# A change to a kernel

A Trainium2 kernel in Tile. Each change is traced through the code before it is run; then its result is given, and at the end why.

## The inputs

From the reference program:

~~~python
D_MODEL = 1024
BATCH = 1
SEQ = 1024
DEPTH = 1
DEC_BATCH = 1
DEC_SEQ = 32
PAST_LEN = 128
CHUNK = 64
MIX_WIDTH = D_MODEL
SB_WIDTH = MIX_WIDTH // 2
SB_HEADS = 8
SB_HEAD_DIM = SB_WIDTH // SB_HEADS
SB_BLOCK = 128
SB_SCALE = SB_HEAD_DIM ** -0.5
GLA_WIDTH = MIX_WIDTH - SB_WIDTH
GLA_HEADS = 4
GLA_KEY_WIDTH = GLA_WIDTH // 2
GLA_HEAD_K = GLA_KEY_WIDTH // GLA_HEADS
GLA_HEAD_V = GLA_WIDTH // GLA_HEADS
GLA_SCALE = GLA_HEAD_K ** -0.5
GATE_RANK = 16
GATE_TAU = 16.0
D_FF = ((8 * D_MODEL // 3 + 127) // 128) * 128
IN_WIDTH = 3 * SB_WIDTH + 2 * GLA_KEY_WIDTH + 2 * GLA_WIDTH + GATE_RANK
EPS = 1e-6
kernel_name = 'hymba_stickbreak_gla_macaron_stream_step'
_drawn_inputs = setup_inputs
def setup_inputs(seed: int = 0) -> dict:
    key = jax.random.key(seed)
    ks = jax.random.split(key, 32)
    def nrm(k, shape, scale):
        return jax.random.normal(k, shape, jnp.float32) * scale
    def gain(k, n):
        return 1.0 + nrm(k, (DEPTH, n), 0.05)
    return {
        'x_prompt': nrm(ks[0], (BATCH, SEQ, D_MODEL), 1.0),
        'x_sample': nrm(ks[1], (DEC_BATCH, DEC_SEQ, D_MODEL), 1.0),
        'cache_sb_k': nrm(ks[2], (DEPTH, DEC_BATCH, PAST_LEN, SB_HEADS, SB_HEAD_DIM), 1.0),
        'cache_sb_v': nrm(ks[3], (DEPTH, DEC_BATCH, PAST_LEN, SB_HEADS, SB_HEAD_DIM), 1.0),
        'state_gla': nrm(ks[4], (DEPTH, DEC_BATCH, GLA_HEADS, GLA_HEAD_K, GLA_HEAD_V), 0.5),
        'g_ffn1': gain(ks[5], D_MODEL),
        'w_ffn1_gate': nrm(ks[6], (DEPTH, D_MODEL, D_FF), D_MODEL ** -0.5),
        'w_ffn1_up': nrm(ks[7], (DEPTH, D_MODEL, D_FF), D_MODEL ** -0.5),
        'w_ffn1_down': nrm(ks[8], (DEPTH, D_FF, D_MODEL), D_FF ** -0.5),
        'g_mix': gain(ks[9], D_MODEL),
        'w_in': nrm(ks[10], (DEPTH, D_MODEL, IN_WIDTH), D_MODEL ** -0.5),
        'w_gate_up': nrm(ks[11], (DEPTH, GATE_RANK, GLA_KEY_WIDTH), GATE_RANK ** -0.5),
        'b_gate': nrm(ks[12], (DEPTH, GLA_KEY_WIDTH), 0.1),
        'g_q': gain(ks[13], SB_HEAD_DIM),
        'g_k': gain(ks[14], SB_HEAD_DIM),
        'g_sb_out': gain(ks[15], SB_HEAD_DIM),
        'g_gla_out': gain(ks[16], GLA_HEAD_V),
        'w_out': nrm(ks[17], (DEPTH, MIX_WIDTH, D_MODEL), MIX_WIDTH ** -0.5),
        'g_ffn2': gain(ks[18], D_MODEL),
        'w_ffn2_gate': nrm(ks[19], (DEPTH, D_MODEL, D_FF), D_MODEL ** -0.5),
        'w_ffn2_up': nrm(ks[20], (DEPTH, D_MODEL, D_FF), D_MODEL ** -0.5),
        'w_ffn2_down': nrm(ks[21], (DEPTH, D_FF, D_MODEL), D_FF ** -0.5),
        'g_final': gain(ks[22], D_MODEL),
    }
def setup_inputs(seed=0):
    import zlib
    import numpy as np
    out = dict(_drawn_inputs(seed))
    spreads = {}
    factors = {'g_q': 4.388, 'g_gla_out': 3.283, 'g_ffn2': 3.679}
    for name, (base, spread) in spreads.items():
        noise = np.random.default_rng([zlib.crc32(name.encode()), seed]).standard_normal(out[name].shape)
        drawn = base * np.exp(spread * noise) if base else spread * noise
        out[name] = __import__('jax').numpy.asarray(drawn.astype(out[name].dtype))
    for name, factor in factors.items():
        out[name] = (out[name] * factor).astype(out[name].dtype)
    return out
~~~

## The kernel

This version passes the check below. Parts that the changes do not touch are left out, as marked.

~~~python
from contextlib import ExitStack
import numpy as np
import concourse.bass as bass
import concourse.tile as tile
from concourse import mybir
F32 = mybir.dt.float32
F32R = mybir.dt.float32r
AF = mybir.ActivationFunctionType
ALU = mybir.AluOpType
PSUM = bass.MemoryType.PSUM
P = 128
D = 1024
KT = 8
FT = 22
SEQ = 1024
DEC = 32
PAST = 128
NB = SEQ // P
NR = SEQ + DEC
CW = 352
# ... lines 21 to 28 left out
        self.S, self.now, self.at = S, 0, {}
# ... lines 30 to 59 left out
        self.S, self.jobs, self.bufs = S, jobs, bufs
# ... lines 61 to 71 left out
def split_to(S, hi, lo, src, pool=False):
# ... lines 73 to 84 left out
    nc.vector.scalar_tensor_tensor(t, v, S.eps, t, op0=ALU.add, op1=ALU.mult)
    nc.vector.scalar_tensor_tensor(y, t, -3.0, y, op0=ALU.add, op1=ALU.mult)
def norm_stat(S, cols, last=False):
# ... lines 88 to 90 left out
    st = S.ps.tile([P, CW], F32, name="st", tag="acc")[:, :n]
# ... lines 92 to 100 left out
    nc.tensor.matmul(st, S.ones_d, acc, start=True, stop=not last)
    if last:
        nc.tensor.matmul(st, S.ones_d, sq, start=False, stop=True)
    y, t = new("rs_y", "rsy", 1), new("rs_t", "rst", 1)
    nc.scalar.activation(y, st, AF.Abs_reciprocal_sqrt, bias=S.eps)
# ... lines 106 to 110 left out
    nc.vector.scalar_tensor_tensor(t, st, S.eps, t, op0=ALU.add, op1=ALU.mult)
# ... lines 112 to 121 left out
SW = 264
HALF = 2 * SW
# ... lines 124 to 137 left out
class Halves:
    def __init__(self, S, g, pe):
        self.S, self.g, self.pe = S, g, pe
        self.acc, self.st, self.y = {}, {}, {}
    def square(self, j, d):
        S, nc = self.S, self.S.nc
        x = S.x[d][:, ss(j)]
        if d == 0:
            if j in self.pe:
                self.st[j] = S.ps.tile([P, 2, 512], F32, name="st", tag="acc")[:, 0, :SW]
# ... lines 148 to 157 left out
    def rms(self, j):
        S, nc = self.S, self.S.nc
        if j in self.pe:
            st = self.st[j]
        else:
            st = S.ps.tile([P, 2, 512], F32, name="st", tag="acc")[:, 0, :SW]
# ... lines 164 to 168 left out
        nc.scalar.activation(y, st, AF.Abs_reciprocal_sqrt, bias=S.eps)
# ... lines 170 to 172 left out
        S, nc = self.S, self.S.nc
# ... lines 174 to 180 left out
        S, nc = self.S, self.S.nc
# ... lines 182 to 198 left out
class Rows:
    BLOCKS = [(0, P, 0, 0), (P, P, 0, 1), (2 * P, P, 1, 0), (3 * P, P, 1, 1), (4 * P, P, 1, 2), (5 * P, P, 2, 0), (6 * P, P, 2, 1)]
# ... lines 201 to 203 left out
        self.S, self.src = S, src
        self.at = [pool.tile([P, D], F32, name=f"rows{n}") for n in range(len(self.BLOCKS))]
# ... lines 206 to 208 left out
    def load(self, *blocks):
        for n in blocks:
            r0, rows, _, _ = self.BLOCKS[n]
            self.S.nc.sync.dma_start(self.at[n][:rows], self.src[r0 : r0 + rows])
    def total(self, n, vector=False):
        nc = self.S.nc
        _, rows, g, c = self.BLOCKS[n]
# ... lines 216 to 221 left out
        S, nc, n = self.S, self.S.nc, 3 if g < 2 else 2
# ... lines 223 to 232 left out
    def turn(self, j, bank):
        S = self.S
        for b, n in enumerate(self.QUARTERS[j]):
            _, _, g, c = self.BLOCKS[n]
            rows = P if b < 2 else SW - 2 * P + 8 * j
# ... lines 238 to 241 left out
        self.S = S
        self.src = [wg[0], wu[0], wg[1], wu[1]]
        self.raw, self.w, self.ps = {}, {}, {}
    def load(self, i):
        S = self.S
# ... lines 247 to 250 left out
        S, nc = self.S, self.S.nc
# ... lines 252 to 262 left out
        S = self.S
# ... lines 264 to 274 left out
        S, nc = self.S, self.S.nc
# ... lines 276 to 285 left out
        S = self.S
# ... lines 287 to 289 left out
        S, nc = self.S, self.S.nc
# ... lines 291 to 305 left out
class Step:
    def __init__(self, S, w, i, gate):
        self.S, self.src, self.i, self.gate = S, (w[2 * i], w[2 * i + 1]), i, gate
# ... lines 309 to 312 left out
        S = self.S
# ... lines 314 to 322 left out
        S, nc = self.S, self.S.nc
# ... lines 324 to 348 left out
    def product(self, p):
        S, nc = self.S, self.S.nc
        wn, bn, role = PRODUCTS[p]
        fresh = role not in self.acc
# ... lines 353 to 363 left out
    def after(self, p):
        S, nc = self.S, self.S.nc
        A = {r: t[:, :, :SW] for r, t in self.acc.items()}
        two = lambda t: t.rearrange("p (s n) -> p s n", s=2)
# ... lines 368 to 388 left out
    def out(self, q, u, ps):
        S, nc = self.S, self.S.nc
        two = lambda t: t.rearrange("p (s n) -> p s n", s=2)
# ... lines 392 to 429 left out
        S = self.S
        S.n_kept = getattr(S, "n_kept", 0) + 1
# ... lines 432 to 451 left out
def first_pair(S, H, R, done, op, steps):
# ... lines 453 to 456 left out
    ahead = Ahead()
# ... lines 458 to 552 left out
def gate_up(S, H, op, steps, among, between, tail, xd, chores, R=None):
# ... lines 554 to 556 left out
    E = mybir.EngineType
# ... lines 558 to 564 left out
    for j in range(4) if R is None else ():
        for n, i in enumerate((0, 1, 2, 3) if j < 3 else (0, 2, 1, 3)):
# ... lines 567 to 590 left out
    for t in range(N):
        for n, p in enumerate(ORDER if t else FIRST):
# ... lines 593 to 609 left out
            if t == N - 1:
                tail(p, xd)
# ... lines 612 to 614 left out
PLAIN = (0, 1, 18, 19, 20, 21)
SPLIT = (18, 19)
class DownStep:
    def __init__(self, D, g, m):
        self.D, self.S, self.g, self.m = D, D.S, g, m
        self.odd = m % 2
    def first(self, raw, k):
        S, nc = self.S, self.S.nc
# ... lines 623 to 635 left out
        S, nc = self.S, self.S.nc
# ... lines 637 to 645 left out
    def emit(self, between):
        S, nc = self.S, self.S.nc
# ... lines 648 to 651 left out
        for n, p in enumerate(ORDER):
            wn, bn, role = PRODUCTS[p]
            fresh = role not in acc
            if fresh:
                acc[role] = S.ps.tile([P, 2, 512], F32, name="pd_" + role, tag="acc")
            t, w = acc[role], self.W[wn]
            for s in range(2):
                for k in range(2):
                    b = self.D.part(self.g, n, k)
                    for i, (u, v) in enumerate(((0, 0), (0, 1), (1, 0))):
                        nc.tensor.matmul(
                            t[:, s, :SW], w[:, u, k * P : k * P + P], b[:, v, ss(s)],
                            start=fresh and k == 0 and i == 0, stop=k == 1 and i == 2, skip_group_check=not fresh,
                        )
            ps = t[:, :, :SW]
            if p == 1:
                c1 = new("s1")
                nc.scalar.activation(c1, ps, AF.Copy, scale=0.5)
# ... lines 670 to 681 left out
class Down:
    def __init__(self, S, wd, done=None):
        self.S, self.src, self.done = S, wd, done
# ... lines 685 to 691 left out
        self.tiles = S.h[:4] + S.XX[:2]
# ... lines 693 to 697 left out
    def load_part(self, g, n):
        for k, i in enumerate(PAIRS[g]):
            self.S.nc.sync.dma_start(self.part(g, n, k).bitcast(F32), self.S.parts[i - 1, n])
# ... lines 701 to 727 left out
    def strassen(self, xd):
        S = self.S
        last = len(PAIRS) - 1
        todo = [(lambda n=n: self.plain_tile(n)) for n in range(12)]
        at = {}
        for n, fn in enumerate(todo):
            at[12 + n // 4, n % 4 * 2] = fn
        for j, key in enumerate(((13, 1), (15, 0), (15, 1), (15, 2), (15, 3))):
            at[key] = lambda j=j: self.plain_slab(j)
        E = mybir.EngineType
        with S.tc.manual_schedule(engines={E.PE, E.DVE, E.Activation, E.Pool, E.SP}):
            for i, st in enumerate(self.steps):
                def between(n):
# ... lines 741 to 752 left out
                    if st.g < last and n % 2 == 0 and 4 * (n // 2) + st.m < 7:
                        self.load_part(st.g + 1, 4 * (n // 2) + st.m)
# ... lines 755 to 757 left out
                st.emit(between)
# ... lines 759 to 763 left out
        S = self.S
# ... lines 765 to 771 left out
    def plain_slab(self, j):
        S = self.S
# ... lines 774 to 781 left out
        self.ws.append(w)
    def plain(self, after, cols):
        S, nc = self.S, self.S.nc
        n = len(PLAIN)
        for c, r in enumerate(cols):
            for d in range(KT):
                pd = S.ps.tile([P, CW], F32, name="pd", tag="acc")[:, : r.stop - r.start]
# ... lines 789 to 796 left out
def run(items, filler=()):
    total, cost = sum(w for w, _ in items), sum(c for c, _ in filler)
    filler = list(filler)
    done = spent = n = 0
    for w, fn in items:
# ... lines 802 to 809 left out
def proj(S, src, cb, load=load_halves):
    nc = S.nc
    hold = {}
    def one(c, k):
        def go():
            if "w" not in hold:
                hold["w"] = load(S, src, S.wp, "w")
            if k == 0:
                hold[c] = S.ps.tile([P, CW], F32, name="pj", tag="acc")
            mm3(nc, hold[c], hold["w"], slice(k * P, k * P + P), S.h[k], cs(c), k == 0, k == KT - 1)
            if k == KT - 1:
                cb(c, hold.pop(c))
        return 3, go
# ... lines 823 to 825 left out
def rsqrt_now(S, st, groups):
# ... lines 827 to 830 left out
    nc.vector.tensor_copy(v[:, : n - groups], st[:, : n - groups])
    nc.vector.tensor_copy(v[:DEC, n - groups :], st[:DEC, n - groups : n])
# ... lines 833 to 839 left out
def rsqrt(S, st, groups):
# ... lines 841 to 844 left out
    nc.vector.tensor_scalar_add(v[:, : n - groups], st[:, : n - groups], EPS)
    nc.vector.tensor_scalar_add(v[:DEC, n - groups :], st[:DEC, n - groups : n], EPS)
# ... lines 847 to 849 left out
def means(S, sq, ones, groups, put, root=None):
    nc = S.nc
    hold = {}
    def some(b0):
        def go():
            if b0 == 0:
                hold["sq"] = sq()
                hold["st"] = S.pst.tile([P, CW], F32, name="st", tag="st")
            for b in range(b0, b0 + 3):
                n = P if b < NB else DEC
                out = hold["st"][:n, groups * b : groups * b + groups]
                nc.tensor.matmul(out, hold["sq"][:, b * P : b * P + n], ones[:, :: P // groups], start=True, stop=True)
            if b0 == 6:
                put((root or rsqrt)(S, hold["st"], groups))
        return 2, go
    return [some(b0) for b0 in (0, 3, 6)]
def spread_in(items, at, step, more):
    for n, x in enumerate(more):
        items.insert(at + n * (step + 1), x)
class Norm:
    def __init__(self, S, t, ones, groups, g):
        self.S, self.t, self.ones, self.groups, self.g = S, t, ones, groups, g
    def stat(self, now=False):
        S = self.S
# ... lines 874 to 877 left out
        def put(r):
            self.r = r
            if self.groups > 1:
                f = P // self.groups
                wide = lambda t, r: (t.rearrange("p b (g f) -> p b g f", f=f), r.unsqueeze(3).broadcast_to([*r.shape, f]))
                spread = lambda t, r: S.nc.gpsimd.tensor_copy(*wide(t, r))
                if now:
                    spread = lambda t, r: S.nc.scalar.activation(*wide(t, r), AF.Copy, scale=-0.5)
                big = S.nbuf[1] if S.nbuf else S.big.tile([P, SEQ], F32, name="nR", tag="b")
                self.r = big[:, :SEQ].rearrange("p (b f) -> p b f", f=P)
                self.last = S.tmp.tile([DEC, 1, P], F32, name="nL", tag="nL", bufs=1)
                spread(self.r, r[:, :NB])
                spread(self.last, r[:DEC, NB:])
        return means(S, square, self.ones, self.groups, put, rsqrt_now if now else None)
    def apply(self):
        return [(2, lambda b0=b0, nb=nb: self.some(b0, nb)) for b0, nb in ((0, 4), (4, 4), (NB, 1))]
    def some(self, b0, nb):
        S, nc, t = self.S, self.S.nc, self.t
        ps = S.ptr.tile([P, 4, P], F32, name="tr", tag="tr")
        rows = P if b0 < NB else DEC
        for b in range(nb):
            if self.groups == 1:
                r = self.r[:rows, b0 + b].broadcast_to([rows, P])
            else:
                r = self.r[:, b0 + b] if b0 < NB else self.last[:, 0]
            nc.tensor.transpose(ps[:, b, :rows], r, S.ident[:rows, :rows])
        w = nb * P if b0 < NB else DEC
        tb = t[:, b0 * P : b0 * P + w]
        nc.vector.scalar_tensor_tensor(tb, tb, self.g, ps.rearrange("p b t -> p (b t)")[:, :w], op0=ALU.mult, op1=ALU.mult)
def square_buf(S):
    return S.nbuf[0] if S.nbuf else S.big.tile([P, NR], F32, name="sqb", tag="f", bufs=2)
def rows_of(S, src, put):
    nc = S.nc
    def four(b0):
        def go():
            ps = S.ptr.tile([P, 4, P], F32, name="tr", tag="tr")
            for b in range(4):
                nc.tensor.transpose(ps[:, b], src()[:, (b0 + b) * P : (b0 + b + 1) * P], S.ident)
            put(b0, P, ps)
        return 3, go
    def last():
        ps = S.ptr.tile([P, 4, P], F32, name="tr", tag="tr")
        nc.tensor.transpose(ps[:DEC, 0], src()[:, SEQ:NR], S.ident)
        put(NB, DEC, ps[:DEC, 0:1])
    return [four(0), four(4), (1, last)]
HS = [slice(0, 64), slice(64, 128)]
def gla_lowrank(S, A, G):
# ... lines 925 to 930 left out
    def one(c):
        def go():
            ps = S.ps.tile([P, CW], F32, name="plr", tag="acc")
            for k in range(KT):
                for a in range(2):
                    nc.tensor.matmul(ps[:32], w[:, k], S.h[k][:, a, cs(c)], start=(k == 0 and a == 0), stop=(k == KT - 1 and a == 1))
            nc.scalar.activation(G.lr[:, cs(c)], ps[:32], AF.Copy)
        return 16, go
    return [one(c) for c in range(NCH)]
def gla_qk(S, A, hp):
    nc = S.nc
    qg, kg = S.x[4 + 2 * hp], S.x[5 + 2 * hp]
    win, load = (A["win2"], load_halves) if hp else (A["win"], load_split)
    q = proj(S, win[12 + hp], lambda c, ps: nc.scalar.activation(qg[:, cs(c)], ps, AF.Copy, scale=0.125), load)
    k = proj(S, win[14 + hp], lambda c, ps: nc.vector.tensor_copy(kg[:, cs(c)], ps), load)
    return q, k
def gla_v(S, A, hp, vs):
    nc = S.nc
    def put(h):
        def cb(c, ps):
            if c == 0:
                vs.append(S.stage.tile([P, NR], F32, name="vs", tag="kf" if h == 0 else "vf"))
            nc.scalar.activation(vs[h][:, cs(c)], ps, AF.Copy)
        return cb
    return [proj(S, A["win2"][16 + 2 * hp + h], put(h)) for h in range(2)]
def gla_items(S, A, G, hp, vs):
    nc = S.nc
    qg, kg = S.x[4 + 2 * hp], S.x[5 + 2 * hp]
    E = lambda name: G.e.tile([P, NR], F32, name=name, tag="E")
    items = []
    T = Ctx()
    T.X = {}
    def logits(c):
        def go():
            if c == 0:
                T.B = G.one.tile([P, NR], F32, name="B", tag="B")
                T.a = E("absl")
            ps = S.pst.tile([P, CW], F32, name="plg", tag="st")
            nc.tensor.matmul(ps, G.wgu[:, hp * P : hp * P + P], G.lr[:, cs(c)], start=True, stop=True)
            nc.scalar.activation(T.a[:, cs(c)], ps, AF.Abs, bias=G.bg[:, hp : hp + 1])
            nc.vector.tensor_scalar(T.B[:, cs(c)], ps, G.bg[:, hp : hp + 1], 0.0, op0=ALU.add, op1=ALU.min)
            if c == NCH - 1:
                nc.scalar.activation(T.a, T.a, AF.Exp, scale=-1.0)
                nc.scalar.activation(T.a, T.a, AF.Ln, bias=1.0)
                nc.vector.tensor_sub(T.B, T.B, T.a)
                nc.vector.tensor_tensor_scan(T.B, G.reset, T.B, 0.0, op0=ALU.mult, op1=ALU.add)
                T.M = {6: level_operand(6), 5: level_operand(5)}
        return go
    def clear():
        T.AT = [G.one.tile([P, NB + 1, P], F32, name=f"AT{h}", tag=f"AT{h}") for h in range(2)]
        for h in range(2):
            nc.gpsimd.memset(T.AT[h], 0.0)
    blk = lambda t, n, half: t[:, :n].rearrange("p (b two h) -> p b two h", two=2, h=half)
    def level_operand(lv):
        half = 1 << lv
        n = SEQ if lv >= 5 else NR
        M = E("M")
        b4, m4, q4, k4 = (blk(t, n, half) for t in (T.B, M, qg, kg))
        ref = b4[:, :, 0, half - 1 : half].broadcast_to([P, n // (2 * half), half])
        nc.vector.tensor_sub(m4[:, :, 1], b4[:, :, 1], ref)
        nc.vector.tensor_sub(m4[:, :, 0], ref, b4[:, :, 0])
        nc.scalar.activation(M[:, :n], M[:, :n], AF.Exp, scale=1.0 / 16)
        nc.vector.tensor_mul(m4[:, :, 0], m4[:, :, 0], k4[:, :, 0])
        nc.vector.tensor_mul(m4[:, :, 1], m4[:, :, 1], q4[:, :, 1])
        return M
    def ahead(lv):
        if lv >= 0:
# ... lines 998 to 1033 stand in the diff
        mask = G.masks[:rows, mask, :w]
        if lv is not None:
# ... lines 1036 to 1053 stand in the diff
                elif lv == 3:
                    products(1)
                else:
                    products(0)
                    carry()
        return go
    def products(lv):
        pr = E("pr")
        n = NR
        if lv is None:
            nc.vector.tensor_mul(pr, qg, kg)
        elif lv == 1:
            m4 = blk(T.M[1], NR, 2)
            for i in range(2):
                o = pr[:, i * NR // 2 : (i + 1) * NR // 2].rearrange("p (b t) -> p b t", t=2)
                nc.vector.tensor_mul(o, m4[:, :, 1], m4[:, :, 0, i : i + 1].broadcast_to([P, NR // 4, 2]))
        else:
            n = NR // 2
            b4, q4, k4 = (blk(t, NR, 1) for t in (T.B, qg, kg))
            o = pr[:, :n].unsqueeze(2)
            nc.vector.tensor_sub(o, b4[:, :, 1], b4[:, :, 0])
            nc.scalar.activation(pr[:, :n], pr[:, :n], AF.Exp, scale=1.0 / 16)
            nc.vector.tensor_mul(o, o, q4[:, :, 1])
            nc.vector.tensor_mul(o, o, k4[:, :, 0])
        T.X[lv] = []
        for h in range(2):
            x = G.e.tile([P, NR], F32R, name="X", tag="E")
            split_to(S, x[HS[h], :n], x[HS[1 - h], :n], pr[HS[h], :n])
            T.X[lv].append(x)
    def sums(lv, h, c0, n, b0, nb, mask):
        def go():
            ps = S.pz.tile([P, 512], F32, name="sm", tag="z")
            nc.tensor.matmul(ps[:, :n], G.ones, T.X[lv][h][:, c0 : c0 + n], start=True, stop=True)
            rows = P if b0 < NB else DEC
            src = ps[:rows, :n].rearrange("p (b t) -> p b t", b=nb)
            if lv is not None:
                src = src.rearrange("p b (g t) -> p b g t", t=1 << lv)
            put(h, b0, nb, lv, mask, src)
        return n / 384, go
    def last_levels(lv):
        if lv is None:
            cols = [(0, 512, 0, 4, 6), (512, 512, 4, 4, 6), (SEQ, DEC, NB, 1, 6)]
        else:
            cols = [(i * 528 + c, n, b0, nb, i + lv) for i in range(1 + lv) for c, n, b0, nb in ((0, 512, 0, 8), (512, 16, NB, 1))]
        return [sums(lv, h, *c) for h in range(2) for c in cols]
    def carry():
        qe, kb = E("qe"), E("kb")
        T.qe, T.kb = qe, kb
        for n0, n1, w in ((0, SEQ, P), (SEQ, NR, DEC)):
            bv = T.B[:, n0:n1].rearrange("p (b t) -> p b t", t=w)
            nc.vector.tensor_sub(kb[:, n0:n1].rearrange("p (b t) -> p b t", t=w), bv[:, :, w - 1 : w].broadcast_to([P, (n1 - n0) // w, w]), bv)
        nc.scalar.activation(kb, kb, AF.Exp, scale=1.0 / 16)
        nc.vector.tensor_mul(kb, kb, kg)
        nc.scalar.activation(qe, T.B, AF.Exp, scale=1.0 / 16)
        nc.vector.tensor_mul(qe, qe, qg)
        T.dec = G.one.tile([P, NB + 1], F32, name="dec", tag="dec")
        nc.scalar.activation(T.dec[:, :NB].unsqueeze(2), T.B[:, :SEQ].rearrange("p (b t) -> p b t", t=P)[:, :, P - 1 : P], AF.Exp, scale=1.0 / 16)
        nc.scalar.activation(T.dec[:, NB : NB + 1], T.B[:, NR - 1 : NR], AF.Exp, scale=1.0 / 16)
        T.kr = G.one.tile([P, NB + 1, P], F32, name="kr", tag="kr")
        T.st = [None] * (NB + 1)
        T.s0 = G.st.tile([P, P], F32, name="s0", tag="S")
        nc.sync.dma_start(T.s0, A["state"][hp])
    T.vr = None
    def put_v(h):
        def put(b0, rows, ps):
            if T.vr is None:
                T.vr = G.one.tile([P, NB + 1, 2, P], F32, name="vr", tag="vr")
            nc.scalar.activation(T.vr[:rows, b0 : b0 + ps.shape[1], h], ps, AF.Copy)
        return put
    def state(b):
        def go():
            rows = P if b < NB else DEC
            ps = S.pav.tile([P, 2, P], F32, name="ps_s", tag="av")
            nc.tensor.matmul(ps, T.kr[:rows, b], T.vr[:rows, b], start=True, stop=True)
            new = G.st.tile([P, P], F32, name="Sn", tag="S")
            for h in range(2):
                if b == 0:
                    nc.vector.tensor_copy(new[HS[h]], ps[HS[h], h])
                else:
                    old = T.st[b - 1] if b < NB else T.s0
                    nc.vector.scalar_tensor_tensor(new[HS[h]], old[HS[h]], T.dec[HS[h], b : b + 1], ps[HS[h], h], op0=ALU.mult, op1=ALU.add)
            T.st[b] = new
# ... lines 1136 to 1157 stand in the diff
    early = hp == 1
    if early:
        items += vt[0] + vt[1]
# ... lines 1161 to 1175 stand in the diff
    T = Ctx()
    q = T.q = S.x[p]
    T.k = T.v = None
    def put_k(c, ps):
        if c == 0:
            T.k = S.stage.tile([P, NR], F32, name="kf", tag="kf")
            T.nk = Norm(S, T.k, S.ones64, 2, S.vec[:, 1:2])
        nc.scalar.activation(T.k[:, cs(c)], ps, AF.Copy)
    def put_v(c, ps):
        if c == 0:
            T.v = S.stage.tile([P, NR], F32, name="vf", tag="vf")
        t = S.tmp.tile([P, 1 + CW], F32, name="vt", tag="vt")
        if c == 0:
            nc.gpsimd.memset(t[:, 0:1], 0.0)
        else:
            nc.gpsimd.tensor_copy(t[:, 0:1], T.part[:, CW:])
        nc.scalar.activation(t[:, 1:], ps, AF.Copy)
        nc.sync.dma_start(A["v"][p][:, cs(c)], t[:, 1:])
        n = CW if c < NCH - 1 else SEQ - c * CW
        nc.gpsimd.tensor_sub(T.v[:, c * CW : c * CW + n], t[:, 1 : n + 1], t[:, :n])
        if n < CW:
            nc.gpsimd.tensor_sub(T.v[:, SEQ : SEQ + 1], t[:, n + 1 : n + 2], S.cvl[:, p : p + 1])
            nc.gpsimd.tensor_sub(T.v[:, SEQ + 1 :], t[:, n + 2 :], t[:, n + 1 : CW])
        T.part = t
    def put_q(c, ps):
        if c == 0:
            T.sq = square_buf(S)
        nc.scalar.activation(T.sq[:, cs(c)], ps, AF.Square)
        nc.vector.tensor_scalar(q[:, cs(c)], ps, S.vec[:, 0:1], 0.125, op0=ALU.mult, op1=ALU.mult)
    def scales(r):
        T.rq = r
        T.rn = S.tmp.tile([P, NB + 1, 2], F32, name="rn", tag="rn")
        nc.gpsimd.tensor_scalar_mul(T.rn, T.rq, -1.0)
    pq = proj(S, A["win2"][p], put_q)
    pk = proj(S, A["win2"][4 + p], put_k)
    pv = proj(S, A["win2"][8 + p], put_v)
    for n in norms[:1]:
        spread_in(pq[0], 0, 7, n.stat())
        pq[2][8:8] = [(4, lambda n=n: [x[1]() for x in n.apply()])]
# ... lines 1215 to 1220 left out
        T.sk = T.nk.stat()
# ... lines 1222 to 1227 left out
    fill.append((0, done))
    return T, fill
def sb_operands(S, A, T, p):
    nc = S.nc
    q, k, v = T.q, T.k, T.v
    T.qh, T.ql, T.ks = ([S.att.tile([P, NR], F32R, name=n, tag=n) for _ in range(2)] for n in ("qh", "ql", "ks"))
    if p > 0:
        split_to(S, T.qh[1], T.ql[1], q)
        for t in (T.qh, T.ql):
            for h in range(2):
                nc.sync.dma_start(t[0][HS[h]].bitcast(F32), t[1][HS[0]].bitcast(F32))
            nc.sync.dma_start(t[1][HS[0]].bitcast(F32), t[1][HS[1]].bitcast(F32))
        a, b = T.ks
        nc.scalar.activation(a, k, AF.Copy)
        nc.sync.dma_start(b[HS[0]].bitcast(F32), a[HS[1]].bitcast(F32))
        nc.vector.tensor_sub(b[HS[1]], k[HS[1]], a[HS[1]].bitcast(F32))
        nc.vector.tensor_sub(a[HS[1]], k[HS[0]], a[HS[0]].bitcast(F32))
    else:
        for h in range(2):
            a, b = HS[h], HS[1 - h]
# ... lines 1248 to 1252 left out
    T.vs = None
    def put(dst, src):
        d4 = dst.rearrange("p b (f d) -> p b f d", d=64)
        split_to(S, d4[:, :, 0::3], d4[:, :, 1:3], src.rearrange("p b (h d) -> p b h d", d=64))
    def put_rows(b0, rows, ps):
        if T.vs is None:
            T.vs = S.att.tile([P, NB + 1, 2 * P], F32R, name="vs", tag="vs", bufs=1)
        put(T.vs[:rows, b0 : b0 + ps.shape[1]], ps)
    T.kc = S.att.tile([P, 2, PAST], F32R, name="kc", tag="kc", bufs=1)
    T.vc = S.att.tile([P, 1, 2 * P], F32R, name="vc", tag="vc", bufs=1)
    ck = S.tmp.tile([P, PAST], F32, name="ck", tag="ck", bufs=1)
    nc.sync.dma_start(ck, A["ck"][p])
    for h in range(2):
        split_to(S, T.kc[HS[h], h], T.kc[HS[1 - h], h], ck[HS[h]])
# ... lines 1267 to 1270 left out
    put(T.vc, cv[:, 1:])
    return rows_of(S, lambda: v, put_rows)
def av_sum(S, out, av, h):
    nc = S.nc
    a, b = slice(64 * h, 64 * h + 64), slice(64 - 64 * h, 128 - 64 * h)
    n = av.shape[-1]
    t = S.tmp.tile([P, 256], F32, name="avt", tag="avt")
    nc.scalar.activation(t[a, :n], av[b], AF.Copy)
    nc.vector.tensor_add(out, t[a, :n], av[a])
class Block:
    def __init__(self, S, T, p, h, i):
        self.S, self.T, self.p, self.h, self.i = S, T, p, h, i
    def scores(self):
        S, T, h, i = self.S, self.T, self.h, self.i
# ... lines 1285 to 1287 left out
        f = S.big.tile([P, NR], F32, name="f", tag="f", bufs=2)
        w = S.big.tile([P, SEQ], F32, name="w", tag="b")
# ... lines 1290 to 1301 left out
        S, T, i = self.S, self.T, self.i
# ... lines 1303 to 1306 left out
        ps = S.ptr.tile([P, 4, P], F32, name="tr", tag="tr")
# ... lines 1308 to 1312 left out
    def values(self):
        S, T, h, j = self.S, self.T, self.h, self.i // 2
        wt = T.wt.pop((h, j))
        av = S.pav.tile([P, 256], F32, name="av", tag="av")
        nk = 2 * j + 2
        for kb in range(nk):
            o = P if kb == nk - 1 else 0
            for a in range(2):
                S.nc.tensor.matmul(av[:, o:], T.vs[:, kb, h * P : h * P + P], wt[kb // 4][:, kb % 4, a, o:], start=kb == 0 and a == 0, stop=kb == nk - 1 and a == 1)
        av_sum(S, S.x[self.p][HS[h], j * 256 : j * 256 + 256], av, h)
class Sample:
    W = PAST + DEC
    def __init__(self, S, T, p):
        self.S, self.T, self.p = S, T, p
    def scores(self):
        S, T, W = self.S, self.T, self.W
        nc = S.nc
        z = S.pz.tile([P, 512], F32, name="zs", tag="z")
        f = S.tmp.tile([DEC, 2, W], F32, name="fs", tag="fs", bufs=1)
        w = self.w = S.tmp.tile([DEC, 2, W], F32, name="ws", tag="ws", bufs=1)
        zv = z[:DEC, : 2 * W].rearrange("p (h s) -> p h s", h=2)
        for h in range(2):
            qh, ql, kn = T.qh[h][:, SEQ:NR], T.ql[h][:, SEQ:NR], T.ks[h][:, SEQ:NR]
# ... lines 1336 to 1339 left out
        for h in range(2):
            nc.scalar.activation(f[:, h], zv[:, h], AF.Sigmoid, scale=T.rn[:DEC, NB, h : h + 1])
            nc.scalar.activation(w[:, h], zv[:, h], AF.Sigmoid, scale=T.rq[:DEC, NB, h : h + 1])
            nc.vector.tensor_mul(w[:, h, PAST:], w[:, h, PAST:], S.mask[:DEC, :DEC])
            wr = w[:, h][:, ::-1]
            nc.vector.tensor_tensor_scan(wr, f[:, h][:, ::-1], wr, 0.0, op0=ALU.mult, op1=ALU.add)
    def turn(self):
        S, w = self.S, self.w
        nc = S.nc
        ps = S.ptr.tile([P, 4, P], F32, name="tr", tag="tr")
        for h in range(2):
            nc.tensor.transpose(ps[:, 0, h * DEC : h * DEC + DEC], w[:, h, :PAST], S.ident[:DEC, :DEC])
            nc.tensor.transpose(ps[:DEC, 1, h * DEC : h * DEC + DEC], w[:, h, PAST:], S.ident[:DEC, :DEC])
        self.wc = S.tmp.tile([P, 2, 2 * DEC], F32R, name="wc", tag="wc", bufs=1)
        self.wn = S.tmp.tile([DEC, 2, 2 * DEC], F32R, name="wn", tag="wn", bufs=1)
        split_to(S, self.wc[:, 0], self.wc[:, 1], ps[:, 0, : 2 * DEC])
        split_to(S, self.wn[:, 0], self.wn[:, 1], ps[:DEC, 1, : 2 * DEC])
    def values(self):
        S, T = self.S, self.T
        nc = S.nc
        av = S.pav.tile([P, 256], F32, name="avs", tag="av")
        for h in range(2):
            o = av[:, h * DEC : h * DEC + DEC]
            hc, hw = slice(h * P, h * P + P), slice(h * DEC, h * DEC + DEC)
            for a in range(2):
                nc.tensor.matmul(o, T.vc[:, 0, hc], self.wc[:, a, hw], start=a == 0, stop=False)
            for a in range(2):
                nc.tensor.matmul(o, T.vs[:DEC, NB, hc], self.wn[:, a, hw], start=False, stop=a == 1)
            av_sum(S, S.x[self.p][HS[h], SEQ:NR], o, h)
def sb_items(S, A, T, p, vt):
    T.wt = {}
    blocks = [Block(S, T, p, h, i) for h in range(2) for i in range(NB)]
    sm = Sample(S, T, p)
    items = [(1, blocks[0].scores)] + vt[:1] + [(1, blocks[1].scores)] + vt[1:] + [(1, blocks[2].scores)]
    late = None
    for n, b in enumerate(blocks):
        w = (b.i + 2) / 3
        for k0 in range(0, b.i + 1, 4):
            items.append((w, lambda b=b, k0=k0: b.turn(k0)))
        if late is not None:
            items.append((w, late))
# ... lines 1381 to 1383 left out
        if n + 3 < len(blocks):
            items.append((w, blocks[n + 3].scores))
        if n == 2:
            items.append((1, sm.scores))
        if n == 4:
            items.append((1, sm.turn))
        if n == 6:
            items.append((1, sm.values))
    items.append((1, late))
    return items
def out_group(S, parts, d, c):
    nc = S.nc
    ps = S.ps.tile([P, CW], F32, name="po", tag="acc")
    n = 4 * len(parts)
    for m in range(n):
        slabs, k0 = parts[m // 4]
# ... lines 1400 to 1403 left out
def body(tc, A):
    nc = tc.nc
    S = Ctx()
    S.nc = nc
    S.tc = tc
# ... lines 1409 to 1411 left out
    with ExitStack() as top:
        pool = opener(top)
        const = pool("const")
        S.eps = const.tile([P, 1], F32, name="eps")
# ... lines 1416 to 1418 left out
        S.ones_d = const.tile([P, P], F32, name="ones_d")
# ... lines 1420 to 1422 left out
        S.ident, S.ones64, S.mask = (consts[:, n] for n in range(3))
        S.ones128 = const.tile([P, P], F32, name="ones128")
        nc.vector.memset(S.ones128, 1.0 / P)
        S.vec = const.tile([P, 4], F32, name="vec")
        S.cvl = const.tile([P, 4], F32, name="cvl")
        S.mhalf = const.tile([P, 2 * NB + 2], F32, name="mhalf")
        nc.gpsimd.memset(S.mhalf, -0.5)
        xp = pool("xp")
        xall = xp.tile([P, KT, NR], F32, name="x")
        S.x = [xall[:, d] for d in range(KT)]
# ... lines 1433 to 1436 left out
        hp = pool("hp")
        S.h = [hp.tile([P, 2, NR], F32R, name=f"h{d}") for d in range(KT)]
        S.wp = pool("wp", 2)
        S.hidden, S.hid2, S.parts = A["hid"], A["hid2"], A["parts"]
        def ffn_pools(es, part, inner, between=None, late=False):
            S.ps = opener(inner)("psf", 4, space=PSUM)
            def parts_pool():
                parts = opener(part)("parts", side="right")
                S.XX = [parts.tile([P, 2, NR], F32R, name=f"part{k}") for k in range(6)]
# ... lines 1446 to 1465 left out
        def parts(H, *names):
            return [lambda n=n, k=k: H.part(n, k, 0 if n == "T3" else 2) for n in names for k in range(4)]
        mix = lambda *ls: [fn for fns in zip(*ls) for fn in fns]
        with ExitStack() as es:
# ... lines 1470 to 1472 left out
            S.rows = opener(inner)("rows")
            wide = es.enter_context(ExitStack())
            H = Halves(S, gains[:, 0], ())
# ... lines 1476 to 1496 left out
            def done():
                wide.close()
                S.parts_pool()
                downs.append(Down(S, A["w1d"]))
# ... lines 1501 to 1512 left out
            G = Ctx()
# ... lines 1514 to 1519 left out
        with ExitStack() as es:
# ... lines 1521 to 1525 left out
            S.ptr = pool("pst", 2, space=PSUM)
            S.pav = pool("psv", 1, space=PSUM)
            S.pst = pool("psn", 1, space=PSUM)
            with ExitStack() as eg:
                pool = opener(eg)
                G.e, G.small, G.one, G.st = pool("ge", 5), pool("gs"), pool("g1"), pool("gst", NB + 2)
                S.big = pool("gbig", 2)
                S.nbuf = None
                G.reset = G.small.tile([P, NR], F32, name="reset")
# ... lines 1535 to 1542 left out
                nc.scalar.activation(G.ones, S.ones128, AF.Copy, scale=float(P))
# ... lines 1544 to 1553 left out
                def gate(h):
                    def cb(c, ps):
                        t = S.tmp.tile([P, CW], F32, name="rs", tag="sq")
                        o = S.x[4 + h][:, cs(c)]
                        if h < 2:
                            o = S.tmp.tile([P, CW], F32, name="oc", tag="oc", bufs=1)
# ... lines 1560 to 1574 left out
            with ExitStack() as eg:
# ... lines 1576 to 1589 left out
                for p in range(4):
# ... lines 1591 to 1593 left out
                    else:
# ... lines 1595 to 1606 left out
                        st, tn = prev.stat(), prev.apply()
                        rd = [(1, lambda n=n: ready(n // 3, n % 3)) for n in range(9)]
                        among = [st[:1], st[1:2], st[2:] + [(0, lambda: back(4))]] + [[r] for r in rd[:3]]
                        among += [tn[:1], tn[1:2], tn[2:] + [(0, lambda: back(5))], rd[3:4], rd[4:6]] + [[r] for r in rd[6:]]
                        fill = [x for n, g in enumerate(groups[:-5]) for x in [g] + (among[n] if n < len(among) else [])]
                    items = sb_items(S, A, T, p, vt)
                    run(items, fill)
# ... lines 1614 to 1617 left out
                st, g = prev.stat(True), last_groups
                for item in (g[0], st[0], g[1], st[1], st[2], g[2], g[3], g[4]):
                    item[1]()
                for item, n in zip(prev.apply(), (slice(0, 512), slice(512, SEQ), slice(SEQ, NR))):
# ... lines 1622 to 1624 left out
        with ExitStack() as es:
            H = Halves(S, gains[:, 2], ())
# ... lines 1627 to 1643 left out
            def outs():
                with ExitStack() as eo:
                    slb = opener(eo)("slb", 4)
                    slabs_b = [load_split(S, A["wo"][4 + j], slb, "slb") for j in range(4)]
                    two = [S.ps.tile([P, 2, 512], F32, name="po", tag="acc") for d in range(4)]
# ... lines 1649 to 1724 left out
def layouts(i):
    c = np.ascontiguousarray
    rows = lambda p, s: np.concatenate([p.reshape(SEQ, -1), s.reshape(DEC, -1)], 0)
    tiles = lambda w: c(w.reshape(KT, P, -1, P).transpose(2, 1, 0, 3)).reshape(-1, P, KT * P)
    def down(w):
        tile = lambda f, d: w[f * P : f * P + P, d * P : d * P + P]
        out = []
        for g in PAIRS:
            blocks = []
# ... lines 1734 to 1737 left out
        blocks = [w[f * P : f * P + P, m * 256 : m * 256 + 256] for m in range(4) for f in PLAIN]
# ... lines 1739 to 1756 left out
    two = lambda v: np.concatenate([v[0], v[0]])
# ... lines 1758 to 1765 left out
def kernel(**inputs):
# ... lines 1767 to 1777 left out
    A["parts"] = nc.dram_tensor("part_spill", (FT // 2 - 3, 7, P, 2, HALF), F32, kind="Internal").ap()
# ... lines 1779 to 1798 left out
~~~

## The check

Each version is built for the chip and then run in the instruction-level simulator with its race detector on. The run must end, and the outputs must be finite and agree with the reference within bounds. A version can fail by a data race, a semaphore race, a deadlock, NaN or inf, wrong values, a read of memory that it has not written, or a refusal by the build. The simulator fills memory that was never written with NaN and refuses most reads of bytes that still belong to an earlier tile. Tile gives a tile its slot at its first write; tiles of one tag take their slots in the order in which the code first writes them, while other ready work may be reordered; a deadlock over slots is found when the kernel is built.

## Change 1, to the kernel above

~~~diff
--- before.py
+++ after.py
@@ -998,36 +998,26 @@
             T.M[lv] = level_operand(lv)
     def pair(name):
         return [S.pz.tile([P, 512], F32, name=name, tag="z") for _ in range(2)]
-    def level6(b0):
-        def go():
-            if b0 == 0:
-                T.ps = pair("g6")
-            M, ps = T.M[6], T.ps
-            for b in range(b0, b0 + 4):
-                o = b * P
-                for h in range(2):
-                    nc.tensor.matmul(ps[h][:64, b * 64 : b * 64 + 64], M[HS[h], o : o + 64], M[HS[h], o + 64 : o + P], start=True, stop=True)
-            if b0:
-                for h in range(2):
-                    nc.scalar.activation(T.AT[h][0:64, 0:NB, 64:P], ps[h][:64].rearrange("p (b t) -> p b t", b=NB), AF.Copy)
-                ahead(4)
-        return go
-    def level5(b0):
-        def go():
-            if b0 == 0:
-                T.ps = pair("g5")
-            M, ps = T.M[5], T.ps
-            for b in range(b0, b0 + 4):
-                o = b * 64
-                for h in range(2):
-                    nc.tensor.matmul(ps[h][:32, b * 32 : b * 32 + 32], M[HS[h], o : o + 32], M[HS[h], o + 32 : o + 64], start=True, stop=True)
-            if b0 == 12:
-                for h in range(2):
-                    p4 = ps[h][:32].rearrange("p (b two t) -> p b two t", two=2, t=32)
-                    nc.scalar.activation(T.AT[h][0:32, 0:NB, 32:64], p4[:, :, 0], AF.Copy)
-                    nc.scalar.activation(T.AT[h][64:96, 0:NB, 96:P], p4[:, :, 1], AF.Copy)
-                ahead(3)
-        return go
+    def level6():
+        M, ps = T.M[6], pair("g6")
+        for b in range(NB):
+            o = b * P
+            for h in range(2):
+                nc.tensor.matmul(ps[h][:64, b * 64 : b * 64 + 64], M[HS[h], o : o + 64], M[HS[h], o + 64 : o + P], start=True, stop=True)
+        for h in range(2):
+            nc.scalar.activation(T.AT[h][0:64, 0:NB, 64:P], ps[h][:64].rearrange("p (b t) -> p b t", b=NB), AF.Copy)
+        ahead(4)
+    def level5():
+        M, ps = T.M[5], pair("g5")
+        for b in range(2 * NB):
+            o = b * 64
+            for h in range(2):
+                nc.tensor.matmul(ps[h][:32, b * 32 : b * 32 + 32], M[HS[h], o : o + 32], M[HS[h], o + 32 : o + 64], start=True, stop=True)
+        for h in range(2):
+            p4 = ps[h][:32].rearrange("p (b two t) -> p b two t", two=2, t=32)
+            nc.scalar.activation(T.AT[h][0:32, 0:NB, 32:64], p4[:, :, 0], AF.Copy)
+            nc.scalar.activation(T.AT[h][64:96, 0:NB, 96:P], p4[:, :, 1], AF.Copy)
+        ahead(3)
     def put(h, b0, n, lv, mask, src):
         out = T.AT[h][:, b0 : b0 + n] if b0 < NB else T.AT[h][:DEC, NB : NB + 1, :DEC]
         rows, _, w = out.shape
@@ -1036,18 +1026,27 @@
             out = out.rearrange("p b (g two t) -> p b g two t", two=2, t=1 << lv)[:, :, :, 1]
             mask = mask.rearrange("p (g two t) -> p g two t", two=2, t=1 << lv)[:, :, 1]
         nc.vector.copy_predicated(out, mask.unsqueeze(1).broadcast_to(list(out.shape)), src)
-    def gram(lv, b0, n):
+    def tail(name):
+        pools = ((S.pst, "st", CW), (S.pav, "av", 256))
+        return [pool.tile([P, n], F32, name=name, tag=tag)[:, :DEC] for pool, tag, n in pools]
+    def gram(lv, b0):
         def go():
             pss = pair("gr")
-            w = P if b0 < NB else DEC
-            for b in range(b0, b0 + n):
+            outs = [[pss[h][:, b * P : b * P + P] for h in range(2)] for b in range(4)]
+            if b0:
+                outs.append(tail("grl"))
+            for b, out in enumerate(outs):
+                w = P if b0 + b < NB else DEC
                 for h in range(2):
-                    m = T.M[lv][HS[h], b * P : b * P + w]
-                    nc.tensor.matmul(pss[h][:w, (b - b0) * P : (b - b0) * P + w], m, m, start=True, stop=True)
+                    m = T.M[lv][HS[h], (b0 + b) * P : (b0 + b) * P + w]
+                    nc.tensor.matmul(out[h][:w, :w], m, m, start=True, stop=True)
             for h in range(2):
-                ps = pss[h].rearrange("p (b t) -> p b t", t=P)
-                put(h, b0, n, lv, 1 + lv, ps[:w, :n, :w].rearrange("p b (g two t) -> p b g two t", two=2, t=1 << lv)[:, :, :, 1])
-            if b0 == 8:
+                for b, n, ps in ((b0, 4, pss[h]), (NB, 1, outs[-1][h])):
+                    if b < NB or b0:
+                        w = P if b < NB else DEC
+                        ps = ps.rearrange("p (b t) -> p b t", b=n)
+                        put(h, b, n, lv, 1 + lv, ps[:w, :, :w].rearrange("p b (g two t) -> p b g two t", two=2, t=1 << lv)[:, :, :, 1])
+            if b0:
                 if lv == 4:
                     ahead(2)
                     ahead(1)
@@ -1136,22 +1135,28 @@
             if b >= NB - 1:
                 nc.sync.dma_start(A["sp" if b < NB else "ss"][hp], new)
         return go
-    def outp(b0, n):
+    def outp(b0):
         def go():
             pss = pair("go")
-            for b in range(b0, b0 + n):
+            blocks = [(b0 + b, [pss[h][:, b * P : b * P + P] for h in range(2)]) for b in range(4)]
+            if b0:
+                blocks.append((NB, tail("gol")))
+            for b, outs in blocks:
                 rows = P if b < NB else DEC
-                outs = [pss[h][:, (b - b0) * P : (b - b0) * P + rows] for h in range(2)]
                 for h in range(2):
-                    nc.tensor.matmul(outs[h], T.vr[:rows, b, h], T.AT[h][:rows, b, :rows], start=True, stop=b == 0)
+                    fresh = b in (b0, NB)
+                    nc.tensor.matmul(outs[h], T.vr[:rows, b, h], T.AT[h][:rows, b, :rows], start=fresh, stop=b == 0, skip_group_check=True)
+            for b, outs in blocks:
+                rows = P if b < NB else DEC
                 s = None if b == 0 else T.st[b - 1] if b < NB else T.s0
                 for h in range(2 if b else 0):
-                    nc.tensor.matmul(outs[h], s[HS[h]], T.qe[HS[h], b * P : b * P + rows], start=False, stop=True)
-            w = n * P if b0 < NB else DEC
+                    nc.tensor.matmul(outs[h], s[HS[h]], T.qe[HS[h], b * P : b * P + rows], start=False, stop=True, skip_group_check=True)
             for h in range(2):
-                nc.scalar.activation(S.x[4 + 2 * hp + h][:, b0 * P : b0 * P + w], pss[h][:, :w], AF.Copy)
+                o = S.x[4 + 2 * hp + h]
+                nc.scalar.activation(o[:, b0 * P : b0 * P + 512], pss[h], AF.Copy)
+                if b0:
+                    nc.scalar.activation(o[:, SEQ:NR], blocks[-1][1][h], AF.Copy)
         return go
-    parts = ((0, 4), (4, 4), (8, 1))
     diag = last_levels(None)
     items += [(0, lambda: products(None))] + [(1, logits(c)) for c in range(NCH)] + [(0, clear)]
     vt = [rows_of(S, lambda h=h: vs[h], put_v(h)) for h in range(2)]
@@ -1161,15 +1166,15 @@
     items += diag
     if not early:
         items.append((24, lambda: None))
-    items += [(3, level6(b0)) for b0 in (0, 4)] + [(3, level5(b0)) for b0 in (0, 4, 8, 12)]
+    items += [(6, level6), (12, level5)]
     for lv in range(4, 1, -1):
-        items += [(2 * n, gram(lv, b0, n)) for b0, n in parts]
+        items += [(8 + b0 // 4, gram(lv, b0)) for b0 in (0, 4)]
     items += last_levels(1) + last_levels(0)
     if not early:
         items += vt[0] + vt[1]
     items += rows_of(S, lambda: T.kb, lambda b0, rows, ps: nc.vector.tensor_copy(T.kr[:rows, b0 : b0 + ps.shape[1]], ps))
     items += [(2, state(b)) for b in range(NB + 1)]
-    items += [(4 * n, outp(b0, n)) for b0, n in parts]
+    items += [(16 + b0 // 2, outp(b0)) for b0 in (0, 4)]
     return items
 def sb_project(S, A, p, norms=()):
     nc = S.nc
~~~

### Trace

1. The hunks in order.
- `level6`, `level5`: the per-`b0` closures become one function each. They use the same `pair` tiles (`S.pz`, tag "z", [128, 512] fp32, one bank each), the same `T.AT` slices and the same `ahead(4)` and `ahead(3)`.
- `tail`, `gram`: the decode block (b = 8) moves into the `b0 = 4` call. It writes two new PSUM tiles, `S.pst` tag "st" [128, 352] and `S.pav` tag "av" [128, 256], both cut to `[:, :32]`.
- `outp`: the same merge. All `vr × AT` matmuls come first, then all `s × qe` matmuls. `start=fresh` is true only for b in (b0, 8), and `skip_group_check=True` is added. The evacuation is 512 columns plus the tail.
- `parts` is removed, and the item lists and weights change.

2. `level6`. b = 0..7 writes `ps[h][:64, 64b : 64b+64]`: columns 0:64 first, 256:320 at b = 4, 448:512 last. M is read at o = 0..896, up to column 1024, which `level_operand` writes (n = SEQ for lv ≥ 5). Each matmul has `start=True, stop=True`, so nothing accumulates. `level5`: b = 0..15, columns 32b up to 512, o up to 960+64 = 1024. The instruction sequence equals the old one. Filler work can no longer fall between the pieces, so the two "z" tiles are held over fewer foreign instructions.

3. Row tiles. `M[HS[0]]` starts at partition 0 and `M[HS[1]]` at partition 64, so h = 0 and h = 1 are different row tiles. The Trainium skill ("PSUM — Partial Sum Buffer") says two row tiles must not write one bank at the same time. Does the tail put both in one bank? `tail` draws h = 0 from pool "psn" and h = 1 from pool "psv", which are separate live tiles in separate banks. The four full blocks use `pss[h]`, one bank per h. In `gram` no bank receives both row tiles.

4. `gram`, `b0 = 0`. `outs` has 4 entries and w = 128. `m` covers columns 0..512 and the output is `pss[h]` columns 128b. In the put loop the first tuple gives b = 0, n = 4, and ps becomes [128, 4, 128]. The second tuple has b = 8 and b0 = 0, so `b < NB or b0` is false and it is skipped; `outs[-1][h]` is evaluated but unused.

5. `gram`, `b0 = 4`. Entries 0..3 cover blocks 4..7. Entry 4 is block 8, w = 32, and `m = M[HS[h], 1024:1056]`, written because n = NR for lv ≤ 4. The output is `tail[h][:32, :32]`, fully written with `start=True`. The put reads `ps[:32, :, :32]` of a [128, 1, 32] view, only written bytes. With lv = 4, t = 16 and g = 1; with lv = 2, t = 4 and g = 4. This matches `out` of shape [32, 1, 32] in `put`. The follow-up moves from `b0 == 8` to `if b0:`, which still comes after the last read of `T.M[lv]` and fires once per level. The "E" tag therefore sees the same order of first writes and last reads.

6. Space and slots for the tails. Tag "st" already holds [P, CW] tiles (`plg`, `st`). Tag "av" already holds [P, 2, P] (1 KiB) and [P, 256]. Each is padded to one bank, so PSUM does not grow. Both pools have one buffer. Can a tail wait on a tile whose readers come later in the program? `ps_s` is written and read inside one `state(b)` call, `plg` inside one `logits` call, and each tail inside one `go`. The exception is `means`, which holds `hold["st"]` over three items (b0 = 0, 3, 6). If a filler `stat()` straddled a `gram` item, the tail's first write would wait for the third item's reads. Those reads are on VectorE and depend on `sq`, not on the gram; a cycle would need a scarce slot held by the gram, such as "z". `means` takes none. The lines that interleave fillers with `gla_items` (1535 to 1574) and the body of `run` are left out, so the printed lines show no cycle.

7. `outp`, `b0 = 0`, written-bits per bank `pss[h]`. Block 0 has `start=True`, writes 128 partitions (lhsT `T.vr[:128, b, h]` is [128, 128]) and clears the bits of the whole bank in all four quadrants, then writes columns 0:128. Blocks 1, 2 and 3 have `start=False`. Do they add onto stale data? The Trainium skill ("PSUM — Partial Sum Buffer") states that a matmul without the first flag overwrites where the bit is clear, and names this idiom: first flag on the first matmul in the bank only, groups on disjoint columns. Columns 128:256, 256:384 and 384:512 are clear and are overwritten. The Trainium skill ("TensorE: Matmul & The Clock Gate") states that matmuls start and end in program order. The ordering of block 0 before blocks 1..3 rests on Tile keeping the same-tile writes in code order.

8. Second loop, `b0 = 0`. b = 0 runs `range(0)`, so there is no state term and columns 0:128 keep the first product. b = 1..3 add `T.st[b-1][HS[h]]` ([64, 128]) times `T.qe[HS[h], 128b : 128b+128]` with `start=False`. Were the bits wiped in between? No `start=True` falls on that bank after block 0, so the bits set in the first loop remain and the sums accumulate. A `start=True` per block would have broken this order; `fresh = b in (b0, NB)` avoids it.

9. `outp`, `b0 = 4`. Block 4 is fresh and 5..7 overwrite. Block 8 is fresh in its own banks: lhsT `T.vr[:32, 8, h]` [32, 128], rhs `T.AT[h][:32, 8, :32]`, output [128, 32], equal to the tail view. The second loop uses `T.st[3..6]` and then `T.s0` with `T.qe[HS[h], 1024:1056]`. All of these are written by `state` and `carry`, which precede `outp` in `items`. The tail's start clears only the "st" or "av" bank.

10. Tile modes within one bank in `outp`. Bank `pss[1]` gets full 128-row matmuls and then 64-row ones at partition 64. The tail for h = 1 gets a 32-row matmul at partition 0, followed later by a 64-row one at partition 64. The collision of step 3 is stated for row tiles of one tiling mode; these are different modes. The matmuls directly adjacent in the second loop alternate h and so alternate banks. All 64-row writes into one bank come from the same row tile.

11. Evacuation and hazards. ScalarE reads `pss[h]` whole, 512 columns, all written on 128 partitions, into `x[:, 0:512]` or `x[:, 512:1024]`. It reads the tail [128, 32] into `x[:, 1024:1056]`. ScalarE reading PSUM is legal, as is VectorE's `copy_predicated` with one PSUM input. The destinations alias `qg` and `kg`, whose last readers (`products(0)`, `carry`) come earlier. No manual semaphores are added or removed; Tile derives them from these accesses. `skip_group_check` is an argument the kernel already passes in `DownStep.emit`, here covering groups opened without a start. No printed line still uses `parts` from this scope.

12. Weighing. No fault is certain. The riskiest new access is the `start=False` write of blocks 1..3 and 5..7 into fresh columns, closed by `fresh = b in (b0, NB)` on a 128-partition output that clears the whole bank once. Next is a slot cycle on the single-buffer tag "st", which would need unseen interleaving and would show as a deadlock at build. The forecast is a pass.

Verdict before the run: it passes the check (chance of passing: 77 in 100).

### Result

The version passed the check.

## Why change 1 passed

A near version failed with a data race:

~~~text
PsumBankConflict: PSUM bank conflict (core 0): PE WRITE(grl_8885) and the earlier PE WRITE(grl_8885) both use PSUM bank 7, partitions 0-31, and nothing orders them: the earlier instruction is PE instruction #5942 and engine PE is only synchronized with PE instructions through #5912. PSUM collision: two Tensor Engine matmuls from different row tiles (stationary operands at SBUF partitions 0 and 64, tiling mode 64x32) write the same PSUM bank quadrant (partitions 0-31 and 0-31) without ordering. The PE array runs different row tiles of one tiling mode concurrently; on trn2 this is NRT error 1004 (PSUM_COLLISION) at 4 or more fp32 columns per matmul and silently wrong sums at 1-2 columns.
[cut]
~~~

From that version to this one:

~~~diff
--- before.py
+++ after.py
@@ -1028,6 +1028,6 @@
         nc.vector.copy_predicated(out, mask.unsqueeze(1).broadcast_to(list(out.shape)), src)
     def tail(name):
-        ps = S.pst.tile([P, CW], F32, name=name, tag="st")
-        return [ps[:, h * DEC : h * DEC + DEC] for h in range(2)]
+        pools = ((S.pst, "st", CW), (S.pav, "av", 256))
+        return [pool.tile([P, n], F32, name=name, tag=tag)[:, :DEC] for pool, tag, n in pools]
     def gram(lv, b0):
         def go():
@@ -1145,5 +1145,5 @@
                 rows = P if b < NB else DEC
                 for h in range(2):
-                    fresh = b == b0 or b == NB and h == 0
+                    fresh = b in (b0, NB)
                     nc.tensor.matmul(outs[h], T.vr[:rows, b, h], T.AT[h][:rows, b, :rows], start=fresh, stop=b == 0, skip_group_check=True)
             for b, outs in blocks:
~~~

The riskiest place is the decode block in `gram(lv, 4)`. Its two matmuls are issued back to back, with `m = T.M[lv][HS[h], ...]` starting at partition 0 for h = 0 and at partition 64 for h = 1: two row tiles of one tiling mode. Step 3 gave the rule that such tiles must not write one bank at once; the message adds that the array runs them concurrently, so queue order does not guard this.

The near version's `tail` cut both heads from one tile, columns 0:32 and 32:64 of one "st" bank. The message matches: both writes name `grl_8885`, bank 7, partitions 0-31, stationary partitions 0 and 64, mode 64x32. At 32 columns the message gives error 1004 on trn2 (not run on a chip).

The line that holds is `pools = ((S.pst, "st", CW), (S.pav, "av", 256))`: one live tile and one bank per head. Before the change, `pair("gr")` gave the decode block the same protection.

The second hunk follows from the first. With one shared bank only h = 0 carried the start flag; with two banks `fresh = b in (b0, NB)` must start both, or the "av" tail could add onto stale data (not run).

The trace in hindsight. Step 3 decided it: it stated the row-tile rule, asked whether the tail puts both heads in one bank, and closed on the two pools, which is the line the near version lacked. Step 12 ranked the `start=False` writes first and left this risk out of its ranking.

Step 6 rested on left-out lines (the interleaving and the body of `run`), step 7 on Tile keeping same-tile writes in code order, and step 10 on the collision rule being stated for one tiling mode only. The pass settles all three for this build in the simulator; the mixed-mode writes of step 10 on a chip are not run.

To carry over. When a change gives matmul outputs a new PSUM tile, read the start partition of each stationary operand: two row tiles of one tiling mode that write the same quadrant with nothing to order them need separate banks, not separate columns. After splitting a bank, check that each new bank's first matmul has the start flag.
